# A change to a kernel

A Trainium2 kernel in raw Bass. Each change is traced through the code before it is run; then its result is given, and at the end why.

## The inputs

From the reference program:

~~~python
D_MODEL = 1024
BATCH = 1
SEQ = 256
DEPTH = 2
HEAD_DIM = 64
N_HEADS_SB = 8
N_HEADS_RET = 8
N_HEADS_SWA = 16
N_KV_SWA = 4
WINDOW = 128
Q_BLOCK = 128
RET_CHUNK = 128
ROPE_THETA = 10000.0
N_GROUPS = 4
EXPERTS_PER_GROUP = 8
N_EXPERTS = N_GROUPS * EXPERTS_PER_GROUP
TOP_K_IN_GROUP = 2
D_EXPERT = 512
MOE_BLOCK = 256
EPS = 1e-6
W_SB = N_HEADS_SB * HEAD_DIM
W_RET = N_HEADS_RET * HEAD_DIM
IN_AB = 3 * W_SB + 4 * W_RET
OUT_AB = W_SB + W_RET
W_Q_SWA = N_HEADS_SWA * HEAD_DIM
W_KV_SWA = N_KV_SWA * HEAD_DIM
IN_C = W_Q_SWA + 2 * W_KV_SWA
N_EVEN = (DEPTH + 1) // 2
N_ODD = DEPTH // 2
kernel_name = 'hybrid_sb_retnet_swa_hmoe'
_drawn_inputs = setup_inputs
def setup_inputs(seed: int = 0) -> dict:
    key = jax.random.key(seed)
    ks = jax.random.split(key, 20)
    f32 = jnp.float32
    nrm = lambda k, shape, fan_in: jax.random.normal(k, shape, f32) * (fan_in ** -0.5)
    return {
        'x': jax.random.normal(ks[0], (BATCH, SEQ, D_MODEL), f32),
        'attn_norm_g': 1.0 + 0.02 * jax.random.normal(ks[1], (DEPTH, D_MODEL), f32),
        'ffn_norm_g': 1.0 + 0.02 * jax.random.normal(ks[2], (DEPTH, D_MODEL), f32),
        'w_in_ab': nrm(ks[3], (N_EVEN, D_MODEL, IN_AB), D_MODEL),
        'w_out_ab': nrm(ks[4], (N_EVEN, OUT_AB, D_MODEL), OUT_AB),
        'ret_gn_g': 1.0 + 0.02 * jax.random.normal(ks[5], (N_EVEN, W_RET), f32),
        'w_in_c': nrm(ks[6], (N_ODD, D_MODEL, IN_C), D_MODEL),
        'b_in_c': 0.02 * jax.random.normal(ks[7], (N_ODD, IN_C), f32),
        'sinks': 0.5 * jax.random.normal(ks[8], (N_ODD, N_HEADS_SWA), f32),
        'w_out_c': nrm(ks[9], (N_ODD, W_Q_SWA, D_MODEL), W_Q_SWA),
        'b_out_c': 0.02 * jax.random.normal(ks[10], (N_ODD, D_MODEL), f32),
        'w_group': nrm(ks[11], (DEPTH, D_MODEL, N_GROUPS), D_MODEL),
        'w_expert_router': nrm(ks[12], (DEPTH, D_MODEL, N_EXPERTS), D_MODEL),
        'w_gate': nrm(ks[13], (DEPTH, N_EXPERTS, D_MODEL, D_EXPERT), D_MODEL),
        'w_up': nrm(ks[14], (DEPTH, N_EXPERTS, D_MODEL, D_EXPERT), D_MODEL),
        'w_down': nrm(ks[15], (DEPTH, N_EXPERTS, D_EXPERT, D_MODEL), D_EXPERT),
        'final_norm_g': 1.0 + 0.02 * jax.random.normal(ks[16], (D_MODEL,), f32),
    }
def setup_inputs(seed=0):
    import zlib
    import numpy as np
    out = dict(_drawn_inputs(seed))
    spreads = {}
    factors = {'sinks': 4.896, 'final_norm_g': 2.864}
    for name, (base, spread) in spreads.items():
        noise = np.random.default_rng([zlib.crc32(name.encode()), seed]).standard_normal(out[name].shape)
        drawn = base * np.exp(spread * noise) if base else spread * noise
        out[name] = __import__('jax').numpy.asarray(drawn.astype(out[name].dtype))
    for name, factor in factors.items():
        out[name] = (out[name] * factor).astype(out[name].dtype)
    return out
~~~

## The kernel

This version passes the check below. Parts that the changes do not touch are left out, as marked.

~~~python
from contextlib import ExitStack
import numpy as np
import concourse.bass as bass
from concourse import mybir
F32 = mybir.dt.float32
I32 = mybir.dt.int32
ALU = mybir.AluOpType
ACT = mybir.ActivationFunctionType
AX_X = mybir.AxisListType.X
P = 128
D = 1024
S = 256
NB = S // P
KD = D // P
HD = 64
HALF = 512
DEPTH = 2
SB_HEADS = 8
SB_GROUPS = SB_HEADS // 2
RET_HEADS = 8
# ... lines 21 to 34 left out
CAP = 32
QUAD = P // CAP
PASSES = S // CAP
# ... lines 38 to 48 left out
LOGIT_PITCH = 64
# ... lines 50 to 52 left out
EPS = 1e-6
BIG = 1e30
NORMS = 2 * DEPTH + 1
EARLY = {"ident": 128, "before": 128, "neg_from": 128, "cos": NB * HD, "sin": NB * HD}
LATE = {"router": DEPTH * KD * ROUTER, "gn_gain": 4, "swa_mask": TRI, "slots": CAP, "first4": GROUPS,
        "first8": PER_GROUP, "out_bias": KD}
def by_chunk(rows):
    return rows.reshape(-1, P, KD).transpose(1, 0, 2).reshape(P, -1)
def chunk_columns(w):
    return np.ascontiguousarray(w.reshape(D, P, KD).transpose(0, 2, 1).reshape(D, D))
def down_by_chunk(w):
    return np.ascontiguousarray(w.reshape(DEPTH, EXPERTS, DE, P, KD).swapaxes(3, 4).reshape(DEPTH, EXPERTS, DE, D))
# ... lines 65 to 70 left out
def rotary_columns(w):
    cols = np.arange(AB_IN * HALF)
    order = [[j + i for i in (0, 2, 1, 3)] for j in range(0, RET_HEADS, 4)]
    for u in (3, 4):
        unit = [u * HALF + h * HD + half * (HD // 2) + np.arange(HD // 2) for four in order for half in range(2) for h in four]
        cols[u * HALF:(u + 1) * HALF] = np.concatenate(unit)
    return np.ascontiguousarray(w[:, cols])
def rope_by_feature():
    f32 = np.float32
    inv = f32(10000.0) ** (-np.arange(0, HD, 2, dtype=f32) / f32(HD))
    ang = np.arange(S, dtype=f32)[None, :] * np.tile(inv, P // (HD // 2))[:, None]
    return np.concatenate([np.cos(ang), np.sin(ang)], 1).astype(f32)
def tables(attn_norm_g, ffn_norm_g, final_norm_g, ret_gn_g, w_group, w_expert_router, b_out_c):
    f32 = np.float32
    p, c = np.arange(P)[:, None], np.arange(P)[None, :]
    before = (p < c).astype(f32)
    inv = f32(10000.0) ** (-np.arange(0, HD, 2, dtype=f32) / f32(HD))
    ang = np.arange(S, dtype=f32)[:, None] * inv[None, :]
    cos, sin = np.cos(ang), np.sin(ang)
    cos2 = np.concatenate([cos, cos], 1).reshape(NB, P, HD).transpose(1, 0, 2).reshape(P, -1)
    sin2 = np.concatenate([-sin, sin], 1).reshape(NB, P, HD).transpose(1, 0, 2).reshape(P, -1)
    gains = by_chunk(np.concatenate([np.stack([attn_norm_g, ffn_norm_g], 1).reshape(2 * DEPTH, D), final_norm_g[None]]))
# ... lines 93 to 95 left out
    decay = np.where(ahead >= 0, np.exp(log_g[None, :, None] * np.maximum(ahead, 0)), 0) * HD ** -0.5
# ... lines 97 to 99 left out
    row = np.concatenate([np.arange(1, CAP + 1), np.arange(GROUPS, 0, -1), np.arange(PER_GROUP, 0, -1)])
# ... lines 101 to 105 left out
def hybrid_trunk(nc, b_in_c, sinks, w_gate, w_up, w_down, xT, w_ab, w_c, wo_ab, wo_c, gain_table, early_table,
                 late_table, decay_table, rope_table, out):
    ctx = ExitStack()
    with ctx:
        ctx.enter_context(nc.allow_non_contiguous_dma(reason="rows of sinks and biases for every partition"))
        def sb(name, shape, dt=F32):
            return ctx.enter_context(nc.sbuf_tensor(name, shape, dt))
        def sem(name):
            return ctx.enter_context(nc.semaphore(name))
        hT = sb("hT", [P, KD, S])
        hg = sb("hg", [P, KD, S])
        hr = sb("hr", [P, NB, KD, P])
        sq_sum = sb("sq_sum", [P, S])
        gains = sb("gains", [P, NORMS, KD])
        early = sb("early", [P, sum(EARLY.values())])
        late = sb("late", [P, sum(LATE.values())])
# ... lines 122 to 127 stand in the diff
        rstd = sb("rstd", [P, NORMS, NB])
        rank_all = sb("rank_all", [P, NB, PASSES * EXPERTS])
        gate_all = sb("gate_all", [P, NB, EXPERTS])
        tmp = sb("tmp", [P, 784])
        rounds = sb("rounds", [1, DEPTH, 4], I32)
        store = sb("store", [P, STORE])
        ring = store[:, 0:RING * UNIT].rearrange("p (s n) -> p s n", s=RING)
        arena = store[:, RING * UNIT:STORE]
        def flat(v):
            return v.rearrange("p a b -> p (a b)")
        pos = [0]
        def carve(*shape, at=None):
            n = int(np.prod(shape))
            lo = pos[0] if at is None else at
# ... lines 142 to 174 left out
        c_v, c_pT = carve(NB, KV_HEADS * HD), carve(2, TRI)
# ... lines 176 to 188 left out
        c_q, attT = carve(NB, D), carve(KD, S)
# ... lines 190 to 194 left out
        e_y = hg[:].rearrange("p k n -> p (k n)")[:, 0:D].rearrange("p (k c) -> p k c", k=KD)
        xeT = hg[:].rearrange("p k n -> p (k n)")[:, D:D + KD * P].rearrange("p (k n) -> p k n", k=KD)
        early_rows = [flat(hT[:])[:, 0:D], flat(hT[:])[:, D:2 * D]]
        last_y = xeT.rearrange("p (e j) n -> p e j n", e=QUAD)
        last_wT = e_y.rearrange("p (e j) n -> p e (j n)", e=QUAD)
        squared = hr[:].rearrange("p b k c -> p (b k c)").rearrange("p (k n) -> p k n", k=KD)
        outT = squared
# ... lines 202 to 217 left out
        more = small(PASSES - 1)
# ... lines 219 to 225 left out
        ident, before, neg_from = spot["ident"], spot["before"], spot["neg_from"]
# ... lines 227 to 231 left out
        bank = [ctx.enter_context(nc.psum_tensor(f"bank{i}", [P, HALF], F32)) for i in range(8)]
# ... lines 233 to 237 left out
        ones_set = sem("ones_set")
# ... lines 239 to 242 left out
        squares = sem("squares")
        summed = sem("summed")
        dve_chunks = sem("dve_chunks")
        ms_done = sem("ms_done")
        ms_out = sem("ms_out")
        rooted = sem("rooted")
        spread_done = sem("spread_done")
# ... lines 250 to 268 left out
        for l in range(DEPTH):
            m = {n: sem(f"m{l}_{n}") for n in (
                "down_low", "gathered", "xe", "xe_high", "silu", "hidden", "h_turned", "hT", "low_used",
# ... lines 272 to 275 left out
        FIRST_CHUNKS = [slice(0, 2), slice(2, 4), slice(4, KD)]
# ... lines 277 to 281 left out
        LOGIT_BANK, SUM_BANK, FULLEST_BANK = 6, 7, 5
# ... lines 283 to 321 left out
        def swapped(v, heads):
            ps, pn = v.ap[0]
            return bass.AP(v.tensor, v.offset + HD // 2, [[ps, pn], [HD, heads], [-HD // 2, 2], [1, HD // 2]])
        def over_heads(v, heads):
            ps, pn = v.ap[0]
            return bass.AP(v.tensor, v.offset, [[ps, pn], [0, heads], [HD // 2, 2], [1, HD // 2]])
        def spread(v, n):
            return v.unsqueeze(len(v.shape)).broadcast_to([*v.shape, n])
# ... lines 330 to 335 left out
        def of_quad(t, i):
            return spread(t[:, :, bass.ds(QUAD * i, QUAD)], CAP)
        before2 = before.unsqueeze(1).broadcast_to([P, 2, P])
        def chunk_of(banks, k):
            return bank[banks[k % 4]][:, (k // 4) * S:(k // 4 + 1) * S]
        SQUARES = [0, KD, 2 * KD, 2 * KD + KD // 2, 3 * KD + KD // 2]
        SCALED = SQUARES
        ACT_CHUNKS, DVE_CHUNKS = (0, 4, 1, 5), (2, 6, 3, 7)
        assert C_CHUNKS == [k for both in zip(ACT_CHUNKS, DVE_CHUNKS) for k in both]
        C_PIECES = [slice(0, 2), slice(2, 4), slice(4, KD)]
        ACT_LAST, DVE_LAST = (0, 4, 1, 5, 2, 6), (3, 7)
# ... lines 347 to 349 left out
        def head_rows(t, head, chunk=None):
            off = (head % 2) * HD
            return t[off:off + HD, head // 2 if chunk is None else chunk, :]
        block = ctx.enter_context(nc.Block())
        @block.sync
        def _(sp):
# ... lines 356 to 368 left out
            def experts(l):
# ... lines 370 to 373 left out
                sp.dma_start(flat(hT[:]), last_rows[:, 0:HALF_UNIT]).then_inc(m["low_landed"], 16)
# ... lines 375 to 391 left out
                def quad(i, which):
                    sp.compute_val((i % QUADS) * (QUAD * D * DE) * 4)
# ... lines 394 to 412 left out
            for j, ks in enumerate(FIRST_CHUNKS):
                sp.dma_start(hT[:, ks, :], xT[:, ks, :]).then_inc(x_in[j], 16)
# ... lines 415 to 471 left out
            first(1, 4)
            first(1, 6)
            experts(1)
            for j in range(0, KD // 2, 2):
                sp.wait_ge(out_ready, j + 1)
                sp.dma_start(out_v[:, j:KD:4, :], outT[:, j:KD:4, :]).then_inc(out_done, 16)
            sp.wait_ge(out_done, 16 * (KD // 2))
        @block.gpsimd
        def _(pool):
            steps = [0]
            def link(op):
                steps[0] += 1
                op.then_inc(pool_step, 1)
                pool.wait_ge(pool_step, steps[0])
# ... lines 486 to 491 stand in the diff
            def sum_squares(n):
                for k in range(1, KD):
                    pool.wait_ge(squares, SQUARES[n] + k + 1)
                    op = pool.tensor_tensor(sq_sum[:], sq_sum[:] if k > 1 else squared[:, 0, :], squared[:, k, :], ALU.add)
                    if k < KD - 1:
                        link(op)
                op.then_inc(summed, 1)
            inverse_rms(0)
            pool.wait_ge(gains_in, 16)
            pool.wait_ge(late_in, 16)
            for l in range(DEPTH):
                op = pool.tensor_tensor(router[:, l], router[:, l], spread(gains[:, 2 * l + 1, :], ROUTER), ALU.mult)
            op.then_inc(router_scaled, 1)
            for v, dst in enumerate((r_qT, r_kT)):
                pool.wait_ge(ab["rope_mul"], v + 1)
                pool.tensor_tensor(dst[:, 0:4:2, :], rope_a[:, :, 0:S], rope_b[:, :, 0:S], ALU.subtract)
                pool.tensor_tensor(dst[:, 1:4:2, :], rope_a[:, :, S:HALF], rope_b[:, :, S:HALF], ALU.add).then_inc(ab["roped"], 1)
            def experts(l):
                m = moe[l]
                def weighted(i):
                    pool.tensor_tensor(quad_rows(pick_w), quad_rows(pick), of_quad(gate_all, i % QUADS),
                                       ALU.mult).then_inc(m["pick_w"], 1)
# ... lines 514 to 528 left out
            def normalise(pair):
                pool.wait_ge(cc["inverse"], pair + 1)
                for t in (2 * pair, 2 * pair + 1):
                    for b, cols in enumerate((slice(0, P), slice(P, TRI))):
                        op = pool.tensor_scalar(c_p[:, t % 4, cols], c_p[:, t % 4, cols], c_den[:, t, b:b + 1], None, ALU.mult)
                    op.then_inc(cc["p_scaled"], 1)
            for u in range(C_IN):
# ... lines 536 to 539 left out
                for b in range(NB):
                    op = pool.tensor_tensor(per_head(c_b[:, b, 0:heads * HD], heads),
                                            swapped(c_in[:, b, 0:heads * HD], heads),
                                            over_heads(sin[:, b, :], heads), ALU.mult)
# ... lines 544 to 553 left out
        def _(act):
            steps = [0]
            def link(op):
                steps[0] += 1
                op.then_inc(act_step, 1)
                act.wait_ge(act_step, steps[0])
            act.dma_start(gains[:].rearrange("p n k -> p (n k)"), gain_table).then_inc(gains_in, 16)
            def scale_chunk(n, k):
                act.activation(hg[:, k, :], hT[:, k, :], ACT.Copy, scale=gains[:, n, k:k + 1]).then_inc(scaled, 1)
            def square_chunk(n, k):
                act.activation(squared[:, k, :], hT[:, k, :], ACT.Square, scale=D ** -0.5).then_inc(squares, 1)
            def wait_chunk(n, k):
                act.wait_ge(h_done, KD * (n // 2) + k + 1)
            act.wait_ge(ones_set, 1)
            act.activation(sink_neg[:, 0:1], ones[:, 0:1], ACT.Copy)
# ... lines 569 to 582 left out
            def tokens_out(l):
                n = 2 * l + 1
                act.wait_ge(ms_done, n + 1)
                act.activation(ms[:, n, :], bank[SUM_BANK][:, SUMS:SUMS + NB], ACT.Copy,
                               bias=EPS).then_inc(ms_out, 1)
                act.wait_ge(rooted, n + 1)
# ... lines 589 to 594 left out
            def evac(u, dst, func):
                act.wait_ge(ab["used"], u + 1)
                act.wait_ge(rooted, 1)
# ... lines 598 to 602 left out
            def log1p(g):
                act.wait_ge(ab["z"], g + 1)
                for s in range(2):
# ... lines 606 to 608 left out
                    act.activation(t, t, ACT.Ln, bias=1.0).then_inc(ab["log1p"], 1)
# ... lines 610 to 631 left out
            def experts(l):
# ... lines 633 to 637 left out
                act.activation(chunk_of(H_BANKS, KD - 1), hT[:, KD - 1, :], ACT.Copy).then_inc(h_put, 1)
# ... lines 639 to 652 left out
                def copy_hidden(i):
                    act.wait_ge(m["h_turned"], i + 1)
                    act.activation(flat(e_hT), bank[6][:], ACT.Copy).then_inc(m["hT"], 1)
# ... lines 656 to 692 left out
                for e in range(QUAD):
                    act.wait_ge(m["used"], PER_QUAD * (last + 1) + e)
                    act.activation(last_y[:, e, 1, :], bank[5 + 2 * (e % 2)][:, 0:P], ACT.Copy).then_inc(m["y_high"], 1)
                    if l == DEPTH - 1 and e == 0:
                        act.activation(sink_neg[:, 0:1], ones[:, 0:1], ACT.Sqrt)
                act.wait_ge(m["combined"], 1)
            experts(0)
            def scale_out(n, k):
                act.activation(hg[:, k, :], chunk_of(H_BANKS, k), ACT.Copy, scale=gains[:, n, k:k + 1]).then_inc(scaled, 1)
            def square_out(k):
                act.activation(squared[:, k, :], chunk_of(H_BANKS, k), ACT.Square, scale=D ** -0.5).then_inc(squares, 1)
            for k in ACT_CHUNKS:
                scale_out(2, k)
            for k in ACT_CHUNKS:
                act.activation(hT[:, k, :], chunk_of(H_BANKS, k), ACT.Copy)
            for k in ACT_CHUNKS:
                square_out(k)
            def turn_in(done, n, dst, banks, scale, signal):
                act.wait_ge(done, n)
# ... lines 712 to 714 left out
            def prob(t):
# ... lines 716 to 718 left out
                for b, cols in enumerate((slice(0, P), slice(P, TRI))):
                    op = act.activation(c_p[:, t % 4, cols], c_s[:, t % 2, cols], ACT.Exp, scale=-1.0,
                                        bias=c_min[:, t, b:b + 1], accum_out=c_sum[:, t, b:b + 1])
# ... lines 722 to 735 left out
            turn_in(cc["q_turned"], 1, c_qT[0], (4, 5), -(HD ** -0.5), cc["q"])
            def probs(pair):
                prob(2 * pair)
                prob(2 * pair + 1)
                sink_share(pair)
            probs(0)
            probs(1)
            copy_even(0)
            attended(0)
            for pair in range(2, SWA_HEADS // 2):
                copy_even(pair - 1)
                probs(pair)
                attended(pair - 1)
                if pair == 3:
                    turn_in(cc["q_turned"], 2, c_qT[1], (4, 5), -(HD ** -0.5), cc["q"])
            copy_even(SWA_HEADS // 2 - 1)
            attended(SWA_HEADS // 2 - 1)
# ... lines 753 to 763 stand in the diff
                act.dma_start(out_v[:, j:KD:4, :], outT[:, j:KD:4, :]).then_inc(out_done, 16)
        @block.tensor
        def _(pe):
            def turn(dst, src):
                return pe.transpose(dst, src, ident)
            def mean_squares(n, t):
                pe.wait_ge(summed, n + 1)
                if n == 0:
                    pe.wait_ge(ones_set, 1)
                for b in range(NB):
                    op = pe.matmul(t[:, SUMS + b:SUMS + b + 1], sq_sum[:, b * P:(b + 1) * P], ones[:, 0:1],
                                   start=(b == 0), stop=True, skip_group_check=True)
                op.then_inc(ms_done, 1)
            def spread_rms(n, t):
                pe.wait_ge(rooted, n + 1)
                for b in range(NB):
                    op = pe.matmul(t[:, b * P:(b + 1) * P], rstd[:, n, b:b + 1].broadcast_to([P, P]), ident,
                                   start=(b == 0), stop=True, skip_group_check=True)
                op.then_inc(spread_done, 1)
# ... lines 783 to 788 left out
            def stay_busy(n, lhsT, rhs):
                for _ in range(n):
                    pe.matmul(bank[7][:, 0:rhs.shape[1]], lhsT, rhs, start=True, stop=True)
            def stay_warm(dst, n):
                for _ in range(n):
                    pe.matmul(dst, ident, ones[:], start=False, stop=True, skip_group_check=True)
            pe.wait_ge(ones_set, 1)
            stay_busy(6, ones[:], ones[:])
            def in_proj(u):
# ... lines 798 to 809 left out
                else:
                    for k in range(KD):
# ... lines 812 to 819 left out
                        for c in range(4):
                            op = pe.matmul(dst[c // 2][:, (c % 2) * S:(c % 2 + 1) * S],
                                           slot_in(s)[:, k, c * P:(c + 1) * P], hg[:, k, :],
                                           start=(k == 0 and c % 2 == 0), stop=(k == KD - 1), skip_group_check=True)
# ... lines 824 to 826 left out
            def triangles(dst, kT, qT, pair):
                heads = [(dst[s], head_rows(kT, 2 * pair + s), head_rows(qT, 2 * pair + s)) for s in range(2)]
                for d, k, q in heads:
                    pe.matmul(d[:, 0:S], k[:, 0:P], q, start=True, stop=True, skip_group_check=True)
                for d, k, q in heads:
                    op = pe.matmul(d[:, S:TRI], k[:, P:S], q[:, P:S], start=False, stop=True, skip_group_check=True)
# ... lines 833 to 839 left out
            def stick_sums(g):
                pe.wait_ge(ab["softplus"], 2 * g + 2)
                if g == 0:
                    pe.wait_ge(ones_set, 2)
                    pe.wait_ge(early_in, 16)
                for s in range(2):
                    dst, t = bank[4 + 2 * (g % 2) + s], sb_w[:, 2 * (g % 2) + s, :]
                    for cols, src, m in (((0, S), (0, S), neg_from), ((P, S), (S, TRI), neg_ones[:]),
                                         ((S, TRI), (S, TRI), neg_from)):
                        op = pe.matmul(dst[:, cols[0]:cols[1]], m, t[:, src[0]:src[1]], start=False, stop=True,
                                       skip_group_check=True)
                op.then_inc(ab["cum"], 1)
            def stick_values(g):
# ... lines 853 to 855 left out
                for b, cols, to in ((0, slice(0, P), 0), (0, slice(P, S), 1), (1, slice(S, TRI), 1)):
                    for s in range(2):
                        head = 2 * g + s
                        op = pe.matmul(bank[4 + 2 * (g % 2) + to][s * HD:(s + 1) * HD, TRI:HALF],
                                       sb_v[:, b, head * HD:(head + 1) * HD], sb_w[:, 2 * (g % 2) + s, cols],
# ... lines 861 to 892 left out
            def ret_values(pair):
# ... lines 894 to 896 left out
                for b, frm, to in ((0, slice(0, S), slice(0, S)), (1, slice(S, TRI), slice(P, S))):
                    for s in range(2):
                        head = 2 * pair + s
                        dst = bank[4 + pair // 2][s * HD:(s + 1) * HD, (pair % 2) * S:(pair % 2 + 1) * S]
                        op = pe.matmul(dst[:, to], r_v[:, b, head * HD:(head + 1) * HD], r_w[:, s, frm],
                                       start=(b == 0), stop=(b == 1), skip_group_check=True)
                op.then_inc(ab["ret_o"], 1)
            def out_proj(l, t, unit, part, steps=range(32)):
                for step in steps:
                    k, c = divmod(step, 4)
                    op = pe.matmul(chunk_of(H_BANKS, k), unit[:, c, k * P:(k + 1) * P], t[:, 4 * part + c, :],
                                   start=(part == 0 and c == 0 and k < 4), stop=(part == 1 and c == 3),
                                   skip_group_check=True)
                return op
            def logits_of(l, k):
# ... lines 912 to 914 left out
                for b in range(NB):
                    lo = b * LOGIT_PITCH
                    op = pe.matmul(bank[LOGIT_BANK][:, lo:lo + ROUTER], hT[:, k, b * P:(b + 1) * P],
                                   router[:, l, k, :], start=(k == 0 and b == 0), stop=(k == KD - 1),
                                   skip_group_check=True)
                if k == KD - 1:
                    op.then_inc(once["logits"], 1)
            def turn_rows(l, high):
                pe.wait_ge(scaled, SCALED[2 * l + 1] + 4 * high + 4)
                for b in range(NB):
                    if high:
# ... lines 926 to 928 left out
                        pe.wait_ge((ms_out, hr_done)[b], (2 * l + 2, 4 * l + 1)[b])
# ... lines 930 to 932 left out
            def out_proj_high(l, t, unit, done, chunks=range(4)):
                for k in range(KD):
# ... lines 935 to 937 left out
                    op.then_inc(done, 1)
# ... lines 939 to 974 left out
            def experts(l):
# ... lines 976 to 979 left out
                pe.matmul(ranked, before, one, start=False, stop=False, skip_group_check=True)
                pe.matmul(ranked[:, EXPERTS:NB * EXPERTS], ones[:], one[:, 0:EXPERTS], start=False, stop=True,
                          skip_group_check=True).then_inc(once["ranked"], 1)
# ... lines 983 to 1002 left out
                def first_gates():
                    def gates(lo, hi, copied, count):
                        pe.wait_ge(m[copied], count)
                        return four(0, 0, bank[6], xeT, KD, slice(0, DE), part=(lo, hi))
# ... lines 1007 to 1018 left out
                def four(place, kind, dst, lhsT, steps, cols, part=None):
# ... lines 1020 to 1035 left out
                    for q in range(*(part or (steps,))):
# ... lines 1037 to 1040 left out
                        for s in range(QUAD):
                            rows = slice(s * CAP, (s + 1) * CAP)
# ... lines 1043 to 1049 left out
                            op = pe.matmul(dst[rows, :], lhsT[:, q, rows], moving,
                                           start=(q == 0), stop=(q == steps - 1))
                    return op
                def halves(place, kind, dst, ready=()):
                    for high in range(2):
                        for signal, count in ready[high:high + 1]:
                            pe.wait_ge(signal, count)
                        four(place, kind, dst, xeT, KD, slice(0, DE), part=(4 * high, 4 * high + 4)).then_inc(m["used"], 1)
# ... lines 1058 to 1063 left out
                def combine(i):
# ... lines 1065 to 1067 left out
                    for k in range(KD):
                        pe.matmul(chunk_of(H_BANKS, k), e_y[:, k, :], pick_wT, start=False, stop=False,
                                  skip_group_check=True)
                def last_down(e, t):
# ... lines 1072 to 1082 left out
                    for steps in (range(0, MH // 2), range(MH // 2, MH)):
                        if e == QUAD - 1 and MH - 1 in steps:
                            pe.wait_ge(m["landed"][k], 16 * loads)
                        for j, signal in enumerate((m["down_low"], m["used"])):
                            for q in steps:
                                for s in range(QUAD):
                                    c = s + 4 * j
                                    op = pe.matmul(bank[4 + 2 * (e % 2) + j][s * CAP:(s + 1) * CAP, 0:P], e_hT[:, q, e * CAP:(e + 1) * CAP],
# ... lines 1091 to 1093 left out
                def last_weights():
                    pe.wait_ge(m["pick_w"], n)
                    for e in range(QUAD):
                        for b in range(NB):
                            for s in range(QUAD):
                                op = pe.matmul(of_block(bank[4 + e // 2], 2 * (e % 2) + b)[s * CAP:(s + 1) * CAP, :],
                                               pick_w[:, b, e * CAP:(e + 1) * CAP], ident, start=True, stop=True)
                    op.then_inc(m["pickT"], 1)
                def last_combine(e):
                    for j, ready in enumerate((m["y_low"], m["y_high"])):
                        pe.wait_ge(ready, n + e)
                        for s in range(QUAD):
                            rows = slice(s * CAP, (s + 1) * CAP)
                            op = pe.matmul(chunk_of(H_BANKS, s + 4 * j), last_y[rows, e, j, :], last_wT[rows, e, :],
                                           start=False, stop=e == QUAD - 1, skip_group_check=True)
                    if e == QUAD - 1:
                        op.then_inc(m["combined"], 1)
                def quad(i, place, first=False, second=False, final=False):
                    if not first:
                        turn_weights(i)
                    if final:
                        combine(i)
                        last_weights()
                        stay_busy(24, ident, ones[:])
                    if first:
                        first_gates()
                        pe.wait_ge(once["fullest"], l + 1)
                        pe.transpose(bank[FULLEST_BANK][0:1, FULLEST:FULLEST + P], fullest, ident).then_inc(once["fullest_row"], 1)
                    else:
                        pe.wait_ge(m["hT"], i)
# ... lines 1124 to 1141 left out
                    pe.wait_ge(m["hT"], i + 1)
# ... lines 1143 to 1151 left out
                    four(place, 2, bank[4], e_hT, MH, slice(0, HALF)).then_inc(m["down_low"], 1)
                    four(place, 2, bank[5], e_hT, MH, slice(HALF, D)).then_inc(m["used"], 1)
# ... lines 1154 to 1165 left out
            for b in range(NB):
                for i, k in enumerate(C_CHUNKS):
# ... lines 1168 to 1172 left out
                    if b == 0 and i % 2:
                        pe.wait_ge(dve_chunks, i // 2 + 1)
# ... lines 1175 to 1221 left out
            def swa_values(pair):
                cols = slice(pair // 2 * HD, (pair // 2 + 1) * HD)
# ... lines 1224 to 1229 left out
                heads = [(bank[C_VALUE_BANK][s * HD:(s + 1) * HD, 0:S], c_pT[:, s, :]) for s in range(2)]
                for dst, pT in heads:
                    pe.matmul(dst, c_v[:, 0, cols], pT[:, 0:S], start=True, stop=False, skip_group_check=True)
                for dst, pT in heads:
                    op = pe.matmul(dst[:, P:S], c_v[:, 1, cols], pT[:, S:TRI], start=False, stop=True, skip_group_check=True)
# ... lines 1235 to 1269 left out
                else:
                    out_chunk(pair - 1, 0, 3)
                    turn_p(2 * pair)
                if pair == 3:
                    swa_scores(4)
                out_chunk(pair - 1, 3, 6)
                turn_p(2 * pair + 1)
                if pair < SWA_HEADS // 2 - 2:
                    op = out_chunk(pair - 1, 6, KD)
                if pair == SWA_HEADS // 2 - 1:
                    out_chunk(pair - 1, 6, 7)
                if pair == 4:
                    op.then_inc(cc["used"], 1)
                swa_values(pair)
            out_chunk(SWA_HEADS // 2 - 2, 7, KD)
# ... lines 1285 to 1297 stand in the diff
            def link(op):
                steps[0] += 1
                op.then_inc(dve_step, 1)
                dve.wait_ge(dve_step, steps[0])
            def sum_squares(k):
                if k == 1:
                    dve.wait_ge(squares, 2)
                    dve.tensor_tensor(sq_sum[:], squared[:, 0, :], squared[:, 1, :], ALU.add).then_inc(dve_step, 1)
                    steps[0] += 1
                if k > 1:
                    dve.wait_ge(squares, k + 1)
                    dve.wait_ge(dve_step, steps[0])
                    op = dve.tensor_tensor(sq_sum[:], sq_sum[:], squared[:, k, :], ALU.add)
                    if k == KD - 1:
                        op.then_inc(summed, 1)
# ... lines 1313 to 1315 left out
            def mean_out(n, t):
                dve.wait_ge(ms_done, n + 1)
                dve.tensor_scalar(ms[:, n, :], t[:, SUMS:SUMS + NB], EPS, None, ALU.add).then_inc(ms_out, 1)
# ... lines 1319 to 1322 left out
            dve.wait_ge(rooted, 1)
            dve.wait_ge(spread_done, 1)
            dve.tensor_copy(over_rms, bank[5][:, 0:S])
            dve.tensor_scalar(over_rms_q, bank[5][:, 0:S], HD ** -0.5, None, ALU.mult).then_inc(over_rms_done, 1)
            dve.wait_ge(over_rms_done, 1)
            for u, dst, by in ((0, sb_qT, over_rms_q), (1, sb_kT, over_rms)):
                dve.wait_ge(ab["used"], u + 1)
                for j in range(2):
                    op = dve.tensor_tensor(dst[:, 2 * j:2 * j + 2, :], bank[2 * u + j][:].rearrange("p (c n) -> p c n", c=2),
                                           by.unsqueeze(1).broadcast_to([P, 2, S]), ALU.mult)
                op.then_inc(ab["qk_evac"], 1)
            dve.wait_ge(rope_in, 16)
            link(dve.tensor_tensor(r_rope, r_rope, over_rms.unsqueeze(1).broadcast_to([P, 2, S]), ALU.mult))
            def softplus(g):
                for s in range(2):
                    t = sb_w[:, 2 * (g % 2) + s, :]
                    dve.wait_ge(ab["log1p"], 2 * g + s + 1)
                    link(dve.scalar_tensor_tensor(out=t, in0=bank[4 + 2 * (g % 2) + s][:, 0:TRI], scalar=0.0, in1=t,
                                                  op0=ALU.max, op1=ALU.add))
                    dve.tensor_tensor(diagonal(t), diagonal(t), before2, ALU.mult).then_inc(ab["softplus"], 1)
            def causal_weights(g):
                for s in range(2):
                    t = sb_w[:, 2 * (g % 2) + s, :]
                    dve.wait_ge(ab["expw"], 2 * g + s + 1)
                    dve.scalar_tensor_tensor(out=diagonal(t), in0=diagonal(t), scalar=3e38, in1=before2, op0=ALU.min,
                                             op1=ALU.mult).then_inc(ab["weights"], 1)
# ... lines 1349 to 1353 left out
            def rotate(v):
# ... lines 1355 to 1357 left out
                for j in range(2):
# ... lines 1359 to 1362 left out
                    cosines, sines = (r_rope[:, i:i + 1, :].broadcast_to([P, 2, S]) for i in range(2))
                    dve.tensor_tensor(halves[0], src.rearrange("p (a n) -> p a n", a=2), cosines, ALU.mult)
                    op = dve.tensor_tensor(halves[1], other, sines, ALU.mult)
                op.then_inc(ab["rope_mul"], 1)
            def shift(v):
                dst = (r_qT, r_kT)[v]
                dve.wait_ge(ab["roped"], v + 1)
                for frm, to, chunk, cols, sign in ((0, 1, 0, slice(S, HALF), ALU.add), (2, 3, 0, slice(S, HALF), ALU.add),
                                                   (1, 0, 1, slice(0, S), ALU.subtract), (3, 2, 1, slice(0, S), ALU.subtract)):
                    rows, at = slice(frm * CAP, (frm + 1) * CAP), slice(to * CAP, (to + 1) * CAP)
                    op = dve.tensor_tensor(dst[at, chunk:4:2, :], rope_a[rows, :, cols], rope_b[rows, :, cols], sign)
# ... lines 1374 to 1391 left out
            for head in range(RET_HEADS):
# ... lines 1393 to 1395 left out
                dve.tensor_tensor(r_w[:, head % 2, :], bank[6 + head % 2][:, 0:TRI], decay[:, head, :],
                                  ALU.mult).then_inc(ab["decayed"], 1)
            dve.wait_ge(ab["ret_turned"], 1)
            by_head = [bank[6 + b][:].rearrange("p (h e) -> p h e", e=HD) for b in range(NB)]
            heads_of = [t.rearrange("p b (h e) -> p (b h) e", e=HD) for t in (r_c, r_sq)]
            dve.tensor_reduce(gn_sum[:, 0], by_head[0], AX_X, ALU.add)
            link(dve.tensor_reduce(gn_sum[:, 1], by_head[1], AX_X, ALU.add))
            for b in range(NB):
                dve.scalar_tensor_tensor(out=r_c[:, b].rearrange("p (h e) -> p h e", e=HD), in0=spread(gn_sum[:, b], HD),
                                         scalar=-1.0 / HD, in1=by_head[b], op0=ALU.mult, op1=ALU.add).then_inc(ab["gn_centred"], 1)
            for b in range(NB):
                dve.wait_ge(ab["gn_squared"], b + 1)
                link(dve.tensor_reduce(gn_rstd[:, b], heads_of[1][:, b * RET_HEADS:(b + 1) * RET_HEADS, :], AX_X, ALU.add))
                dve.tensor_scalar(gn_rstd[:, b], gn_rstd[:, b], HD * EPS, None, ALU.add).then_inc(ab["gn_var"], 1)
            dve.wait_ge(ab["act_evac"], 3)
            link(dve.tensor_tensor(flat(r_c), flat(r_c), flat(r_gate), ALU.mult))
            for b in range(NB):
                dve.wait_ge(ab["gn_root"], b + 1)
                rows = heads_of[0][:, b * RET_HEADS:(b + 1) * RET_HEADS, :]
                dve.scalar_tensor_tensor(out=rows, in0=rows, scalar=HD ** 0.5, in1=spread(gn_rstd[:, b], HD),
                                         op0=ALU.mult, op1=ALU.mult).then_inc(ab["gn"], 1)
            for b in range(NB):
                dve.wait_ge(ab["gn_turned"], b + 1)
                dve.tensor_tensor(catT[:, 4:8, b * P:(b + 1) * P], bank[6 + b][:].rearrange("p (c n) -> p c n", c=4),
                                  spread(gn_gain, P), ALU.mult).then_inc(ab["gn_cat"], 1)
            def residual(k, banks, bias=False):
                if bias:
                    op = dve.scalar_tensor_tensor(out=hT[:, k, :], in0=chunk_of(banks, k), scalar=out_bias[:, k:k + 1],
                                                  in1=hT[:, k, :], op0=ALU.add, op1=ALU.add)
                else:
                    op = dve.tensor_tensor(hT[:, k, :], hT[:, k, :], chunk_of(banks, k), ALU.add)
                op.then_inc(h_done, 1)
            def mixer_out(l, done):
                for k in range(KD):
                    dve.wait_ge(done, k + 1)
                    residual(k, H_BANKS, bias=l == 1)
                    if k < KD - 1:
                        dve.wait_ge(h_done, KD * l + k + 1)
                        dve.tensor_copy(chunk_of(H_BANKS, k), hT[:, k, :]).then_inc(h_put, 1)
            dve.wait_ge(late_in, 16)
            mixer_out(0, ab["out"])
            def experts(l):
                m = moe[l]
                dve.wait_ge(once["logits"], l + 1)
                rows = bank[LOGIT_BANK][:, 0:NB * LOGIT_PITCH].rearrange("p (b n) -> p b n", b=NB)
                g_log = rows[:, :, 0:GROUPS]
                e_log = rows[:, :, GROUPS:ROUTER].rearrange("p b (g e) -> p b g e", g=GROUPS)
                firsts = first8.unsqueeze(1).broadcast_to([P, NB * GROUPS, PER_GROUP])
# ... lines 1444 to 1450 left out
                dve.scalar_tensor_tensor(out=g_score, in0=g_less, scalar=0.0,
                                         in1=first4.unsqueeze(1).broadcast_to([P, NB, GROUPS]),
                                         op0=ALU.is_ge, op1=ALU.mult)
                link(dve.scalar_tensor_tensor(out=by_group(e_score), in0=by_group(e_less), scalar=0.0, in1=firsts, op0=ALU.is_ge, op1=ALU.mult))
# ... lines 1455 to 1458 left out
                link(dve.scalar_tensor_tensor(out=by_group(e_rest), in0=by_group(e_hot1), scalar=-BIG, in1=by_group(e_less), op0=ALU.mult, op1=ALU.add))
# ... lines 1460 to 1462 left out
                link(dve.scalar_tensor_tensor(out=by_group(e_score), in0=by_group(e_less), scalar=0.0, in1=firsts, op0=ALU.is_ge, op1=ALU.mult))
                link(dve.tensor_reduce(e_best, e_score, AX_X, ALU.max))
                link(dve.tensor_tensor(e_hot2, e_score, spread(e_best, PER_GROUP), ALU.is_equal))
                link(dve.tensor_tensor(e_both, e_hot1, e_hot2, ALU.add))
                dve.tensor_tensor(chosen, e_both, spread(g_hot, PER_GROUP), ALU.mult).then_inc(once["chosen"], 1)
                dve.wait_ge(once["ranked"], l + 1)
                ranks = rank_all[:, :, 0:EXPERTS]
                def rank_of_pass(j):
                    return dve.tensor_scalar(rank_all[:, :, j * EXPERTS:(j + 1) * EXPERTS], ranks, -float(CAP * j),
                                             None, ALU.add)
                link(dve.scalar_tensor_tensor(out=ranks, in0=bank[LOGIT_BANK][:, RANKS:RANKS + NB * EXPERTS].rearrange("p (b e) -> p b e", b=NB),
                                              scalar=1.0, in1=chosen.rearrange("p b g e -> p b (g e)"),
                                              op0=ALU.add, op1=ALU.mult))
                def one_hot(i, first=False):
                    if not first:
                        dve.wait_ge(m["pick_w"], i)
                    dve.tensor_tensor(quad_rows(pick), slots.unsqueeze(1).unsqueeze(1).broadcast_to([P, NB, QUAD, CAP]),
# ... lines 1480 to 1494 left out
                link(dve.tensor_reduce(g_sum, g_exp, AX_X, ALU.add))
                dve.wait_ge(once["second_exp"], l + 1)
                link(dve.tensor_scalar(e_den, e_ratio, 1.0, None, ALU.add))
                link(dve.tensor_tensor(e_den, e_den, spread(g_sum, GROUPS), ALU.mult))
                link(dve.reciprocal(gate1, e_den))
                link(dve.tensor_tensor(gate1, gate1, g_hot, ALU.mult))
                link(dve.tensor_tensor(gate2, gate1, e_ratio, ALU.mult))
                dve.tensor_tensor(e_gate1, e_hot1, spread(gate1, PER_GROUP), ALU.mult)
                link(dve.tensor_tensor(e_gate2, e_hot2, spread(gate2, PER_GROUP), ALU.mult))
                dve.tensor_tensor(gate_all[:], e_gate1.rearrange("p b g e -> p b (g e)"),
                                  e_gate2.rearrange("p b g e -> p b (g e)"), ALU.add).then_inc(once["gates"], 1)
# ... lines 1506 to 1508 left out
                def hidden(i):
                    dve.wait_ge(m["silu"], i + 1)
                    dve.wait_ge(m["used"], PER_QUAD * i + 4)
                    dve.tensor_tensor(e_h, e_h, bank[7][:], ALU.mult).then_inc(m["hidden"], 1)
# ... lines 1513 to 1517 left out
                for j in range(1, PASSES):
                    op = dve.tensor_scalar(more[0:1, j - 1:j], fullest_all[0:1], CAP * j + 0.5, float(QUADS),
                                           ALU.is_ge, ALU.mult)
                link(op)
                link(dve.tensor_reduce(fullest_all[0:1], more[0:1], AX_X, ALU.add))
                dve.tensor_scalar(rounds[0:1, l, 0:1], fullest_all[0:1], float(QUADS), None, ALU.add)
                dve.tensor_scalar(rounds[0:1, l, 1:2], fullest_all[0:1], float(QUADS - 1), None, ALU.add)
                dve.tensor_scalar(rounds[0:1, l, 2:3], fullest_all[0:1], float(QUADS - 2), None, ALU.add)
                dve.tensor_scalar(rounds[0:1, l, 3:4], fullest_all[0:1], 0.5, float(QUADS // 2 - 1),
                                  ALU.mult, ALU.add).then_inc(once["rounds"], 1)
# ... lines 1528 to 1545 left out
            for k in DVE_CHUNKS:
                dve.tensor_scalar(hg[:, k, :], chunk_of(H_BANKS, k), gains[:, 2, k:k + 1], None, ALU.mult).then_inc(dve_chunks, 1)
            for k in DVE_CHUNKS:
                op = dve.tensor_copy(hT[:, k, :], chunk_of(H_BANKS, k))
            link(op)
            for k in DVE_CHUNKS:
                op = dve.scalar_tensor_tensor(out=squared[:, k, :], in0=hT[:, k, :], scalar=1.0 / D, in1=hT[:, k, :],
                                              op0=ALU.mult, op1=ALU.mult)
            link(op)
            link(dve.tensor_tensor(sq_sum[:], squared[:, 2, :], squared[:, 6, :], ALU.add))
            link(dve.tensor_tensor(sq_sum[:], sq_sum[:], squared[:, 3, :], ALU.add))
            link(dve.tensor_tensor(sq_sum[:], sq_sum[:], squared[:, 7, :], ALU.add))
            for i, k in enumerate(ACT_CHUNKS):
                dve.wait_ge(squares, SQUARES[2] + i + 1)
                op = dve.tensor_tensor(sq_sum[:], sq_sum[:], squared[:, k, :], ALU.add)
# ... lines 1561 to 1565 left out
            link(dve.tensor_scalar(sink_neg[:], sinks_b[:], -1.0, None, ALU.mult))
            dve.wait_ge(rooted, 3)
            def add_bias(u):
                heads = SB_HEADS if u else KV_HEADS
                w = heads * HD
                dve.wait_ge(cc["used"], u + 1)
                for b in range(NB):
                    op = dve.scalar_tensor_tensor(out=c_in[:, b, :], in0=bank[C_IN_BANKS[u][b]][:],
                                                  scalar=rstd[:, 2, b:b + 1], in1=c_bin[:, C_COLS[u]:C_COLS[u] + HALF],
                                                  op0=ALU.mult, op1=ALU.add)
# ... lines 1576 to 1579 left out
                for b in range(NB):
                    op = dve.tensor_tensor(per_head(c_a[:, b, 0:w], heads), per_head(c_in[:, b, 0:w], heads),
                                           over_heads(cos[:, b, :], heads), ALU.mult)
                link(op)
            def add_swapped(u):
                w = (SB_HEADS if u else KV_HEADS) * HD
                dve.wait_ge(cc["rope_swap"], u + 1)
                if u:
                    op = dve.tensor_tensor(c_q[:, :, (u - 1) * HALF:u * HALF], c_a, c_b, ALU.add)
                else:
                    for copy in range(2):
                        for b in range(NB):
                            op = dve.tensor_tensor(
                                c_k[:, b].rearrange("p (h a c) -> p h a c", h=KV_HEADS, a=2)[:, :, copy, :],
                                c_a[:, b, 0:w].rearrange("p (h c) -> p h c", c=HD),
                                c_b[:, b, 0:w].rearrange("p (h c) -> p h c", c=HD), ALU.add)
# ... lines 1596 to 1599 left out
            def masked(t):
# ... lines 1601 to 1603 left out
                for b, cols in enumerate((slice(0, P), slice(P, TRI))):
                    op = dve.tensor_tensor_reduce(out=c_s[:, t % 2, cols], in0=bank[4 + t % 2][:, cols],
                                                  in1=swa_mask[:, cols], scale=1.0, scalar=sink_neg[:, t:t + 1],
                                                  op0=ALU.add, op1=ALU.min, accum_out=c_min[:, t, b:b + 1])
# ... lines 1608 to 1617 left out
            def inverse(pair):
                hs = slice(2 * pair, 2 * pair + 2)
                dve.wait_ge(cc["prob"], 2 * pair + 2)
                dve.wait_ge(cc["sink_exp"], pair + 1)
                link(dve.tensor_tensor(c_den[:, hs, :], c_den[:, hs, :], c_sum[:, hs, :], ALU.add))
                dve.reciprocal(c_den[:, hs, :], c_den[:, hs, :]).then_inc(cc["inverse"], 1)
# ... lines 1624 to 1629 left out
            copy_odd(0)
            inverse(1)
            add_bias(2)
            masked_pair(2)
            copy_odd(1)
            inverse(2)
            add_swapped(2)
            for pair in range(3, SWA_HEADS // 2):
                masked_pair(pair)
                copy_odd(pair - 1)
                inverse(pair)
            copy_odd(SWA_HEADS // 2 - 1)
            mixer_out(1, cc["out"])
            experts(1)
            for k in DVE_LAST:
# ... lines 1645 to 1666 stand in the diff
                else:
                    dve.wait_ge(dve_step, steps[0])
                dve.tensor_tensor(outT[:, j:KD:4, :], hg[:, j:KD:4, :], by, ALU.mult).then_inc(out_ready, 1)
_INS = ["b_in_c", "sinks"]
_TABLED = ["attn_norm_g", "ffn_norm_g", "final_norm_g", "ret_gn_g", "w_group", "w_expert_router", "b_out_c"]
def kernel(**inputs):
    import concourse.bacc as bacc
    from concourse.bass_utils import run_bass_kernel_spmd
    nc = bacc.Bacc("TRN2", target_bir_lowering=False, num_devices=1, dynamic_dma_scratch_size=1024)
    arrays = {f"in_{name}": np.ascontiguousarray(inputs[name]) for name in _INS}
    for name in ("w_gate", "w_up"):
        arrays["in_" + name] = chunks_aside(np.asarray(inputs[name])).reshape(DEPTH, QUADS, P, QUAD * UNIT)
    arrays["in_w_down"] = experts_aside(down_by_chunk(np.asarray(inputs["w_down"]))).reshape(DEPTH, QUADS, P, QUAD * UNIT)
    arrays["xT"] = np.ascontiguousarray(np.asarray(inputs["x"])[0].T.reshape(P, KD, S))
    arrays["w_ab"] = column_units(rotary_columns(np.asarray(inputs["w_in_ab"])[0]), range(0, AB_IN * HALF, HALF))
# ... lines 1682 to 1687 left out
    args.append(nc.dram_tensor("out", (D, S), F32, kind="ExternalOutput").ap())
# ... lines 1689 to 1691 left out
~~~

## The check

Each version is built for the chip and then run in the instruction-level simulator with its race detector on. The run must end, and the outputs must be finite and agree with the reference within bounds. A version can fail by a data race, a semaphore race, a deadlock, NaN or inf, wrong values, a read of memory that it has not written, or a refusal by the build. The simulator fills memory that was never written with NaN and refuses most reads of bytes that still belong to an earlier tile. The race detector takes semaphore waits and drains, with what follows from them, as order. Queue order serves between TensorE's matmuls and transposes, except in the row-tile case below; on another engine it does not order a compute instruction's write after an earlier compute instruction's read, whatever the distance. It also counts as data races, when nothing orders them, two engines on one PSUM bank and 32-partition quadrant, reads included; two matmuls from different row tiles of one tiling mode into one bank and quadrant; and two Pool instructions in which different Q7 cores both read or both write the same 16 partitions, the cores being counted from each operand's start partition. A wait on an engine's compute instruction covers its earlier compute instructions. Most reads of SBUF or PSUM bytes last written under another tensor's name are refused, padding included.

## Change 1, to the kernel above

~~~diff
--- before.py
+++ after.py
@@ -122,6 +122,7 @@
         ones = sb("ones", [P, P])
         neg_ones = sb("neg_ones", [P, P])
         minus_half = sb("minus_half", [P, NB * RET_HEADS])
+        eps = sb("eps", [P, 1])
         sinks_b = sb("sinks_b", [P, SWA_HEADS])
         sink_neg = sb("sink_neg", [P, SWA_HEADS])
         ms = sb("ms", [P, NORMS, NB])
@@ -486,6 +487,7 @@
             link(pool.memset(minus_half[:], -0.5))
             pool.memset(ones[:], 1.0).then_inc(ones_set, 1)
             pool.memset(neg_ones[:], -1.0).then_inc(ones_set, 1)
+            pool.memset(eps[:], EPS).then_inc(ones_set, 1)
             def inverse_rms(n):
                 pool.wait_ge(ms_out, n + 1)
                 pool.tensor_tensor(rstd[:, n, :], ms[:, n, :], minus_half[:, 0:NB], ALU.pow).then_inc(rooted, 1)
@@ -753,11 +755,11 @@
             experts(1)
             for k in ACT_LAST:
                 square_out(k)
-            for k in ACT_LAST[0:3]:
-                scale_out(4, k)
+            scale_out(4, ACT_LAST[0])
+            act.wait_ge(ones_set, 3)
             act.wait_ge(ms_done, NORMS)
-            act.activation(sq_sum[:], bank[4][:, 0:S], ACT.Sqrt).then_inc(ms_out, 1)
-            for k in ACT_LAST[3:]:
+            act.activation(sq_sum[:, 0:HD], bank[4][:, 0:HD], ACT.Sqrt, bias=eps[:, 0:1]).then_inc(ms_out, 1)
+            for k in ACT_LAST[1:]:
                 scale_out(4, k)
             for j in range(1, KD // 2, 2):
                 act.wait_ge(out_ready, j + 1)
@@ -1285,13 +1287,20 @@
             pe.wait_ge(cc["att"], SWA_HEADS // 2)
             out_proj_high(1, attT, slot_out(c_slot(4)), cc["out"], range(3, 4))
             experts(1)
-            sums = ((0, squares, SQUARES[4] + 1), (4, squares, SQUARES[4] + 2), (3, dve_chunks, 5), (1, dve_chunks, 6), (2, dve_chunks, 7))
+            sums = ((0, squares, 1), (4, squares, 2), (1, squares, 3), (3, dve_chunks, 5), (5, squares, 4), (2, squares, 5),
+                    (7, dve_chunks, 6), (6, squares, 6))
             for i, (k, done, count) in enumerate(sums):
-                if i < 2:
-                    stay_busy(1, ident, ones[:])
-                pe.wait_ge(done, count)
-                op = pe.matmul(bank[4][:, 0:S], ones[:], squared[:, k, :], start=(i == 0), stop=(i == 4))
+                pe.wait_ge(done, count + (SQUARES[4] if k in ACT_LAST else 0))
+                for s in range(QUAD):
+                    op = pe.matmul(bank[4][s * CAP:(s + 1) * CAP, 0:HD], ones[:, 0:CAP], squared[:, k, s * HD:(s + 1) * HD],
+                                   start=(i == 0), stop=(i == KD - 1))
             op.then_inc(ms_done, 1)
+            pe.wait_ge(rooted, NORMS)
+            for s in range(QUAD):
+                rows = slice(s * CAP, (s + 1) * CAP)
+                op = pe.matmul(bank[5][:, s * HD:(s + 1) * HD], ident[rows, s * CAP:s * CAP + 1].broadcast_to([CAP, P]),
+                               sq_sum[rows, 0:HD], start=(s == 0), stop=True, skip_group_check=True)
+            op.then_inc(spread_done, 1)
         @block.vector
         def _(dve):
             steps = [0]
@@ -1645,22 +1654,16 @@
                 op = dve.tensor_copy(hT[:, k, :], chunk_of(H_BANKS, k))
             link(op)
             for k in DVE_LAST:
-                op = dve.scalar_tensor_tensor(out=squared[:, k, :], in0=hT[:, k, :], scalar=1.0 / D, in1=hT[:, k, :],
-                                              op0=ALU.mult, op1=ALU.mult)
-            link(op)
-            dve.scalar_tensor_tensor(out=squared[:, 3, :], in0=squared[:, 3, :], scalar=EPS / P, in1=squared[:, 7, :],
-                                     op0=ALU.add, op1=ALU.add).then_inc(dve_chunks, 1)
-            dve.wait_ge(squares, SQUARES[4] + 4)
-            dve.tensor_tensor(squared[:, 1, :], squared[:, 1, :], squared[:, 5, :], ALU.add).then_inc(dve_chunks, 1)
-            dve.wait_ge(squares, SQUARES[4] + 6)
-            dve.tensor_tensor(squared[:, 2, :], squared[:, 2, :], squared[:, 6, :], ALU.add).then_inc(dve_chunks, 1)
+                dve.scalar_tensor_tensor(out=squared[:, k, :], in0=hT[:, k, :], scalar=1.0 / D, in1=hT[:, k, :],
+                                         op0=ALU.mult, op1=ALU.mult).then_inc(dve_chunks, 1)
             for k in DVE_LAST:
                 op = dve.tensor_scalar(hg[:, k, :], hT[:, k, :], gains[:, 4, k:k + 1], None, ALU.mult)
             op.then_inc(dve_step, 1)
             steps[0] += 1
             dve.wait_ge(ms_out, NORMS)
-            link(dve.reciprocal(sq_sum[:], sq_sum[:]))
-            by = sq_sum[:].unsqueeze(1).broadcast_to([P, 2, S])
+            dve.reciprocal(sq_sum[:, 0:HD], sq_sum[:, 0:HD]).then_inc(rooted, 1)
+            dve.wait_ge(spread_done, 2)
+            by = bank[5][:, 0:S].unsqueeze(1).broadcast_to([P, 2, S])
             for j in range(4):
                 if j < 3:
                     dve.wait_ge(scaled, SCALED[4] + 2 * j + 2)
~~~

### Trace

1. The hunks, in order.
- Hunk 1 adds the SBUF tensor `eps`, [128, 1] fp32.
- Hunk 2 adds a Pool memset of `eps`, the third increment of `ones_set`.
- Hunk 3 (ScalarE) leaves one `scale_out(4, k)` before the Sqrt and moves five after it. It adds a wait `ones_set >= 3`. The Sqrt narrows to columns 0:64 of `bank[4]` and `sq_sum`, with bias `eps`.
- Hunk 4 (TensorE) sums eight chunks instead of five, each as four matmuls into partition quadrants of `bank[4]`, and drops two `stay_busy`. It adds a wait `rooted >= 5`, four matmuls into `bank[5]` and an increment of `spread_done`.
- Hunk 5 (VectorE) drops the three pre-sums and increments `dve_chunks` on each square. The reciprocal narrows and increments `rooted`. A wait `spread_done >= 2` is added, and `by` moves from `sq_sum` to `bank[5]`.

2. `eps` and `ones_set`. `eps` itself is 4 bytes a partition; the total cannot be formed from the printed lines. All three increments come from Pool memsets of separate tensors, in the order `ones`, `neg_ones`, `eps`. The existing waits at 1 and 2 keep their meaning. `eps` is written only by its memset, and `act.wait_ge(ones_set, 3)` stands before its only read. A [128, 1] SBUF bias is a legal ScalarE operand, and EPS is now added once per value, in place of 128 times `EPS / P`.

3. The waits of the sum. `SQUARES[4]` = 3·8 + 4 = 28. ScalarE squares chunks 0, 4, 1, 5, 2, 6, raising `squares` to 29, 30, 31, 32, 33, 34. The tuple asks chunk 0 at 29, 4 at 30, 1 at 31, 5 at 32, 2 at 33, 6 at 34, which all match. `dve_chunks` stands at 4 after the four `DVE_CHUNKS` increments of norm 2, in agreement with the old first wait of 5. Chunk 3 raises it to 5 and chunk 7 to 6, as the tuple asks; neither is in `ACT_LAST`, so no offset is added.

4. The sum matmuls into `bank[4]`. For s = 0 the output is partitions 0:32, columns 0:64, from tokens 0:64; s = 2 gives partitions 64:96 from tokens 128:192; s = 3 gives partitions 96:128 from tokens 192:256. Both operands span all 128 partitions, so K = 128 and M = 32: these are four column tiles of one row tile. Can one `start=True` at i = 0 wipe another quadrant's bits? The Trainium skill, PSUM — Partial Sum Buffer, states that the zero region is the bank over the written quadrants only, so the four groups are independent. `stop` falls at i = 7, the last of eight entries. Queue order serves here, and `ms_done` rides on the last matmul, reaching 5 as before.

5. Sqrt and reciprocal. `act.wait_ge(ms_done, NORMS)` orders the read of `bank[4][:, 0:HD]` after all 32 matmuls, which wrote every partition of those columns. The write to `sq_sum[:, 0:HD]` sits behind the same wait as in the old code and covers fewer bytes. `dve.wait_ge(ms_out, NORMS)` then orders the reciprocal. `rooted` is taken as 4 after norms 0 to 3 from `inverse_rms`, whose later calls are in lines left out; the printed waits at 3 and `n + 1` fit that. Pool raises it only after `ms_out`, once per norm, so the reciprocal supplies the fifth increment. `pe.wait_ge(rooted, NORMS)` is met by it.

6. The spread into `bank[5]`, by hand.
- s = 0: operands on partitions 0:32, output `bank[5][:, 0:64]`, `start=True`.
- s = 1: operands on partitions 32:64, output columns 64:128.
- s = 2: operands on partitions 64:96, output columns 128:192.
- s = 3: operands on partitions 96:128, output columns 192:256.
The stationary operand is `ident[rows, s*32]` broadcast to [32, 128], a one in its first row, so each output partition receives row 32·s of `sq_sum`, the inverse rms of tokens 64·s to 64·s + 63. The arithmetic is right: the first matmul clears the bits on all four quadrants and the later ones overwrite their own columns.

7. Are those four writes ordered? K = 32 and M = 128 in each. The Trainium skill, TensorE: Matmul & The Clock Gate, states that the row tile follows the partition where `lhsT` and `rhs` start, and that such matmuls run concurrently. The starts are 0, 32, 64 and 96: four different row tiles of one tiling mode. Each output is `bank[5][:, ...]`, all 128 partitions, so every pair shares the bank and all four quadrants. Disjoint columns give no protection: the Trainium skill, PSUM — Partial Sum Buffer, says different row tiles may not access one bank at once and software must synchronise them. Inside the loop there is no wait; `pe.wait_ge(rooted, NORMS)` precedes it and `op.then_inc(spread_done, 1)` follows it. The check excludes row tiles from queue order and names this pair a data race. `last_combine` differs: its row tile s writes `chunk_of(H_BANKS, s + 4 * j)`, bank `H_BANKS[s]`, one bank per tile. Here s = 0 and s = 1 already collide on `bank[5]`.

8. Earlier users of `bank[5]` and `bank[4]`. ScalarE reads `bank[5 + 2 * (e % 2)]` for `last_y` and raises `y_high`, which `last_combine` waits on before the new matmuls are issued. Other readers of banks 4 and 5 at the end of `experts(1)` are in lines left out.

9. The reader of `bank[5]`. `spread_done` is 1 after the early `spread_rms`, awaited by `dve.wait_ge(spread_done, 1)`; the new increment makes 2. The final `tensor_tensor` takes one PSUM input and one SBUF input, which VectorE allows, and columns 0:256 are all written in step 6.

10. Removed waits. VectorE loses `link` after the squares and the waits `squares >= 32` and `>= 34`. It later overwrites `squared` as `outT`. That write follows `ms_out >= 5`, which follows the Sqrt, `ms_done >= 5`, and TensorE's waits on 34 and 6, so every write and read of `squared` comes first. The removed `link(reciprocal)` is replaced by `rooted` then `spread_done`. The `scaled` order stays 0, 4, 1, 5, 2, 6, giving 29 to 34; the waits 30, 32, 34 cover pairs (0, 4), (1, 5), (2, 6). For j = 3, `dve_step` at `steps[0]` is now the increment on the `hg` write. The five delayed `scale_out` calls wait on nothing that VectorE's output produces, so no cycle forms.

11. Weighing. The counts agree, no wait cycle appears, and the values would be right if the four spread matmuls ran apart. The operand forms, a broadcast stationary and row slices at 96, are legal tile positions, so a refusal by the build is possible but unlikely. The fault of step 7 is present on every schedule that reaches the final norm: four row tiles write `bank[5]` on the same quadrants with no wait between them. The forecast is a data race, a PSUM bank conflict between the s = 0 and s = 1 matmuls.

Verdict before the run: it fails with a data race (chance of passing: 4 in 100).

### Result

The version failed with a data race.

~~~text
PsumBankConflict: PSUM bank conflict (core 0): PE WRITE(bank5) and the earlier PE WRITE(bank5) both use PSUM bank 5, partitions 0-31, and nothing orders them: the earlier instruction is PE instruction #3095 and engine PE is only synchronized with PE instructions through #3094. PSUM collision: two Tensor Engine matmuls from different row tiles (stationary operands at SBUF partitions 0 and 32, tiling mode 32x128) write the same PSUM bank quadrant (partitions 0-127 and 0-127) without ordering. The PE array runs different row tiles of one tiling mode concurrently; on trn2 this is NRT error 1004 (PSUM_COLLISION) at 4 or more fp32 columns per matmul and silently wrong sums at 1-2 columns.
Prior Instruction I-4474 :  PE Matmult wait:S[rooted]>=5 out=[dt.float32@bank5_set:[[512, 128], [1, 64]]] in=[dt.float32@sq_sum_set:[[256, 32], [1, 64]], dt.float32@early_set:[[640, 32], [0, 128]]] start_tensor_calc=True stop_tensor_calc=True tile_size=(32, 128) tile_position=(0, 0) 
Current Instruction I-4475 :  PE Matmult out=[dt.float32@bank5_set+64:[[512, 128], [1, 64]]] in=[dt.float32@sq_sum_set+8192:[[256, 32], [1, 64]], dt.float32@early_set+20512:[[640, 32], [0, 128]]] start_tensor_calc=False stop_tensor_calc=True tile_size=(32, 128) tile_position=(32, 0) 
~~~

## Trying a fix

Step 7 already found this fault: I-4474 (s = 0, `tile_position=(0, 0)`) and I-4475 (s = 1, `tile_position=(32, 0)`) write `bank5` unordered. Rows 0:32 and 32:64 of both operands make them different row tiles. A repair must put all four writes in one row tile.

~~~diff
--- before.py
+++ after.py
@@ -1298,7 +1298,6 @@
             pe.wait_ge(rooted, NORMS)
             for s in range(QUAD):
-                rows = slice(s * CAP, (s + 1) * CAP)
-                op = pe.matmul(bank[5][:, s * HD:(s + 1) * HD], ident[rows, s * CAP:s * CAP + 1].broadcast_to([CAP, P]),
-                               sq_sum[rows, 0:HD], start=(s == 0), stop=True, skip_group_check=True)
+                op = pe.matmul(bank[5][:, s * HD:(s + 1) * HD], ident[:, s * CAP:s * CAP + 1].broadcast_to([P, P]),
+                               sq_sum[:, 0:HD], start=(s == 0), stop=True, skip_group_check=True)
             op.then_inc(spread_done, 1)
         @block.vector
~~~

With K = 128 all four matmuls use one row tile, so queue order serves. Column 32·s of `ident` still picks row 32·s of `sq_sum`; the other rows meet zeros, and all 128 rows of columns 0:64 are finite after the reciprocal. The broadcast column has the form that `spread_rms` uses. Counts and space stay as they were. The remaining risk is a fault behind the first: an unprinted reader of bank 5, or the final multiply. Both look unlikely. Chance of passing: 90 in 100.

The patched version passed the check.

The run confirms that the patched loop is ordered and that the values stay within bounds; it was not run on a chip. The patch cures the fault: the four matmuls share one row tile. It gives up only their running in separate row tiles, and the spread through `bank[5]` stays. The cause's "A repair must put all four writes in one row tile" is too strong: waits between the writes would also order them, and separate banks would avoid the conflict.

## Why change 1 failed

The rule is the one that step 7 cites: different row tiles may not write one bank at once, and software must order them. Before the change `by` came from `sq_sum` over all 256 columns, so no such spread matmul existed. A chip would be harmed too (not run here): the PSUM page cited in step 7 reports error 1004 for such writes at 4 or more fp32 columns, and these have 64.

The trace in hindsight. The forecast was right, and step 7 decided it. Step 1 miscounts hunk 3, and step 10 repeats it with its "five delayed" calls: three `scale_out(4, k)` calls already stood after the Sqrt, so the change moves only two, and no conclusion rests on the count. Steps 5, 8 and 9 rested on left-out lines: the count of `rooted` before the reciprocal, other users of banks 4 and 5, and the count of `spread_done` before the new increment. The patched version keeps those lines and passed, which settles all three for the check. Step 7's contrast with `last_combine` relied on `H_BANKS`, whose values are not printed. The doubt in step 11 about a refusal by the build is settled, since the failing version was built and ran to the spread.

To carry over. When a change gives matmuls operands on fewer than 128 partitions, list each matmul's start partition and output bank and quadrants. Different row tiles of one tiling mode that write one bank and quadrant need a wait, an explicit drain, or separate banks or quadrants, even on disjoint columns; where the full 128 rows give the same product, one row tile avoids the conflict.
